# A change to a kernel

A Trainium2 kernel in Tile for eight cores. Each change is traced through the code before it is run; then its result is given, and at the end why.

## The inputs

From the reference program:

~~~python
D_MODEL = 1024
BATCH = 1
SEQ = 1024
DEPTH = 1
CHUNK = 64
Q_BLOCK = 128
HEAD_DIM = 64
SB_HEADS = D_MODEL // 256
SB_WIDTH = SB_HEADS * HEAD_DIM
RET_HEADS = D_MODEL // 128
RET_WIDTH = RET_HEADS * HEAD_DIM
CONV_WIDTH = D_MODEL - SB_WIDTH - RET_WIDTH
CONV_KERNEL = 31
D_FF = 4 * D_MODEL
EPS = 1e-6
ROPE_BASE = 10000.0
IN_COLS = 3 * SB_WIDTH + 4 * RET_WIDTH + 2 * CONV_WIDTH
kernel_name = "hybrid_sb_retention_conformer_block"
_first_inputs = setup_float32
_narrow_inputs = setup_float32
_drawn_inputs = setup_float32
def setup_float32(seed: int = 0) -> dict:
    key = jax.random.key(0)
    ks = jax.random.split(key, 16)
    f32 = jnp.float32
    nrm = lambda k, shape, s: jax.random.normal(k, shape, f32) * s
    return {
        "x": nrm(ks[0], (BATCH, SEQ, D_MODEL), 1.0),
        "mix_norm_g": 1.0 + nrm(ks[1], (DEPTH, D_MODEL), 0.02),
        "w_in": nrm(ks[2], (DEPTH, D_MODEL, IN_COLS), D_MODEL ** -0.5),
        "sb_q_norm_g": 1.0 + nrm(ks[3], (DEPTH, HEAD_DIM), 0.02),
        "sb_k_norm_g": 1.0 + nrm(ks[4], (DEPTH, HEAD_DIM), 0.02),
        "ret_norm_g": 1.0 + nrm(ks[5], (DEPTH, RET_WIDTH), 0.02),
        "conv_pw_b": nrm(ks[6], (DEPTH, 2 * CONV_WIDTH), 0.02),
        "conv_dw_w": nrm(ks[7], (DEPTH, CONV_KERNEL, CONV_WIDTH), CONV_KERNEL ** -0.5),
        "conv_dw_b": nrm(ks[8], (DEPTH, CONV_WIDTH), 0.02),
        "conv_ln_g": 1.0 + nrm(ks[9], (DEPTH, CONV_WIDTH), 0.02),
        "conv_ln_b": nrm(ks[10], (DEPTH, CONV_WIDTH), 0.02),
        "w_out": nrm(ks[11], (DEPTH, D_MODEL, D_MODEL), D_MODEL ** -0.5),
        "mlp_norm_g": 1.0 + nrm(ks[12], (DEPTH, D_MODEL), 0.02),
        "w_ff1": nrm(ks[13], (DEPTH, D_MODEL, D_FF), D_MODEL ** -0.5),
        "w_ff2": nrm(ks[14], (DEPTH, D_FF, D_MODEL), D_FF ** -0.5),
    }
def setup_float32(seed=0):
    import zlib
    import numpy as np
    out = dict(_first_inputs(seed))
    spreads = {}
    factors = {'mix_norm_g': 2.794,
     'sb_q_norm_g': 34.904,
     'sb_k_norm_g': 43.478,
     'ret_norm_g': 18.833,
     'conv_pw_b': 8.0,
     'conv_dw_b': 15.591,
     'conv_ln_g': 64.0,
     'conv_ln_b': 64.0,
     'mlp_norm_g': 10.447}
    for name, (base, spread) in spreads.items():
        noise = np.random.default_rng([zlib.crc32(name.encode()), seed]).standard_normal(out[name].shape)
        drawn = base * np.exp(spread * noise) if base else spread * noise
        out[name] = __import__('jax').numpy.asarray(drawn.astype(out[name].dtype))
    for name, factor in factors.items():
        out[name] = (out[name] * factor).astype(out[name].dtype)
    return out
def setup_float32(seed=0):
    out = dict(_narrow_inputs(seed))
    wider = {'sb_q_norm_g': 10.31,
     'sb_k_norm_g': 11.25,
     'ret_norm_g': 3.67,
     'conv_ln_g': 4.12,
     'conv_ln_b': 4.04}
    for name, times in wider.items():
        mean = out[name].mean()
        out[name] = (mean + times * (out[name] - mean)).astype(out[name].dtype)
    return out
def setup_float32(seed=0):
    import zlib
    import numpy as np
    out = dict(_drawn_inputs(seed))
    spreads = {}
    factors = {}
    for name, (base, spread) in spreads.items():
        noise = np.random.default_rng([zlib.crc32(name.encode()), seed]).standard_normal(out[name].shape)
        drawn = base * np.exp(spread * noise) if base else spread * noise
        out[name] = __import__('jax').numpy.asarray(drawn.astype(out[name].dtype))
    for name, factor in factors.items():
        out[name] = (out[name] * factor).astype(out[name].dtype)
    return out
def setup_inputs():
    return {k: jnp.asarray(v).astype(jnp.bfloat16) for k, v in setup_float32(0).items()}
~~~

## The kernel

This version passes the check below. Lines that stand in the diff are not repeated here, as marked.

~~~python
from contextlib import ExitStack
import numpy as np
import ml_dtypes
from concourse import bass, mybir
BF = mybir.dt.bfloat16
F32 = mybir.dt.float32
# ... lines 7 to 13 stand in the diff
def _tables():
    bf = ml_dtypes.bfloat16
    T = 1024
    p = np.arange(64)
    inv = 1.0 / (10000.0 ** np.linspace(0.0, 1.0, 32))
    ang = np.arange(T)[None, :] * inv[p // 2][:, None]
    scale = np.concatenate([np.ones(64), np.full(64, 0.125)])[:, None]
    rot_c = np.concatenate([np.cos(ang)] * 2) * scale
    rot_s = np.concatenate([np.sin(ang)] * 2) * scale
    rot = np.stack([rot_c, rot_s], axis=1)
    ident = np.eye(128)
    perm = np.zeros((128, 128))
    for i in range(64):
        perm[2 * i + 1, 2 * i] = -1.0
        perm[2 * i, 2 * i + 1] = 1.0
    i = np.arange(128)
    tri = (i[:, None] > i[None, :]).astype(float)
    ones = np.ones((128, 128))
    mean64 = np.zeros((128, 128))
    mean64[:64, :64] = 1.0 / 64
    mean64[64:, 64:] = 1.0 / 64
    mats = np.stack([ident, perm, tri, ones, mean64, ones / 1024.0, ones / 256.0], axis=1)
    diag = (i[:, None] < i[None, :]).astype(float)
    m0 = np.stack([diag, np.zeros((128, 128))], axis=1)
    m1 = np.stack([np.ones((128, 128)), diag], axis=1)
    masks = np.stack([m0, m1] * 4)
    dec = np.zeros((8, 128, 2, 128))
    sc = np.zeros((8, 128, 4), np.float32)
    for h in range(8):
        lg = np.log(1.0 - 2.0 ** (-5.0 - h))
        rel = i[None, :] - i[:, None]
        dec[h, :, 0] = np.where(rel >= 0, np.exp(lg * np.maximum(rel, 0)), 0.0)
        dec[h, :, 1] = np.exp(lg * (i + 1.0))[None, :]
# ... lines 47 to 53 stand in the diff
    x = ins["x"][0]
    w_in = ins["w_in"][0]
    w_out = ins["w_out"][0]
# ... lines 57 to 118 stand in the diff
            SP.dma_start(out=wo_h[:, :, two, :], in_=w_out[0:256, :].rearrange("(h p) d -> p h d", p=64))
        SP.dma_start(out=wo[:, 8:10, :], in_=w_out[768:1024, :].rearrange("(s p) d -> p s d", p=128))
# ... lines 121 to 263 stand in the diff
                cs = slice((4 * h + c) * 128, (4 * h + c) * 128 + 128)
                PE.matmul(m[:, c * 128 : c * 128 + 128], lhsT=rk[:, cs], rhs=rq[:, cs], start=True, stop=True)
            V.tensor_tensor(
# ... lines 267 to 313 stand in the diff
            s0 = (j // 2) * 128
            t = bank()
            PE.matmul(t[:, s0:512], lhsT=tri, rhs=sp[j][:, s0:512], start=True, stop=True)
            if S is not None:
# ... lines 318 to 324 stand in the diff
            if j:
# ... lines 326 to 405 stand in the diff
                d = 4 * g + q
                o = m[:, q * 128 : q * 128 + 128]
                for n, s in enumerate((8, 9, 0, 1, 2, 3, 4, 5, 6, 7)):
                    r = ycv[:, s - 8, :] if s >= 8 else every[:, s, :]
# ... lines 410 to 450 stand in the diff
            fin = fin_all[:, 8 * c0 : 8 * c1].rearrange("p (r f) -> p r f", r=8)
            with tc.collective(replica_groups=GROUP, shared_outs=[fin], sems=1) as cc:
                (recv,) = cc.sems
                inc = cc.remote_dma_broadcast_einops(fin, yo[:, c0:c1], remote_sem=recv, repeat="R p f -> S p R f")
                cc.wait_inc(recv, inc, acquire=[fin])
            SP.dma_start(out=out_v[:, :, c0:c1], in_=fin)
~~~

## The check

Each version is built for the chip and then run in the instruction-level simulator with its race detector on. The run must end, and the outputs must be finite and agree with the reference within bounds. A version can fail by a data race, a semaphore race, a deadlock, NaN or inf, wrong values, a read of memory that it has not written, or a refusal by the build. The simulator fills memory that was never written with NaN and refuses most reads of bytes that still belong to an earlier tile. Tile gives a tile its slot at its first write; tiles of one tag take their slots in the order in which the code first writes them, while other ready work may be reordered; a deadlock over slots is found when the kernel is built.

## Change 1, to the kernel above

~~~diff
--- before.py
+++ after.py
@@ -7,7 +7,6 @@
 AF = mybir.ActivationFunctionType
 OP = mybir.AluOpType
 GROUP = [list(range(8))]
-PAD = 32
 EPS = 1e-6
 def input_shard_spec():
     return {}
@@ -47,7 +46,14 @@
         sc[h, :, 0] = np.exp(lg * (127.0 - i))
         sc[h, :, 1] = np.exp(lg * 128.0)
         sc[h, :, 2] = 0.0 if h == 0 else 1.0
-    return rot.astype(bf), mats.astype(bf), masks.astype(bf), dec.astype(bf), sc
+    lo, hi = np.float32(EPS).astype(bf), None
+    hi = (np.float32(EPS) - lo.astype(np.float32)).astype(bf)
+    epsm = np.zeros((128, 2, 128))
+    epsm[:, 0, :] = lo.astype(np.float64) / 1024.0
+    epsm[:, 1, :] = hi.astype(np.float64) / 1024.0
+    mats = np.concatenate([mats, epsm], axis=1)
+    core = np.concatenate([masks, dec], axis=2)
+    return rot.astype(bf), mats.astype(bf), core.astype(bf), sc
 def kernel(tc, ins, outs):
     nc = tc.nc
     V, A, G, PE, SP = nc.vector, nc.scalar, nc.gpsimd, nc.tensor, nc.sync
@@ -57,62 +63,79 @@
     w_ff1 = ins["w_ff1"][0]
     w_ff2 = ins["w_ff2"][0]
     out = outs[0][0]
-    rot_d, mats_d, masks_d, dec_d, sc_d = [
-        nc.inline_tensor(t, name=n)
-        for t, n in zip(_tables(), ("t_rot", "t_mats", "t_masks", "t_dec", "t_sc"))
+    rot_d, mats_d, core_d, sc_d = [
+        nc.inline_tensor(t, name=n) for t, n in zip(_tables(), ("t_rot", "t_mats", "t_core", "t_sc"))
     ]
     pid = nc.partition_id()
     par = pid % 2
     hid = pid // 2
+    prev = (pid + 7) % 8
+    HI = slice(64, 128)
+    LO = slice(0, 64)
     with ExitStack() as stack:
-        pp = stack.enter_context(tc.psum_pool(name="ps", bufs=8))
-        late = stack.enter_context(tc.sbuf_pool(name="keep", bufs=1))
-        early = ExitStack()
-        sb = early.enter_context(tc.sbuf_pool(name="early", bufs=1))
+        pp = stack.enter_context(tc.psum_pool(name="ps", bufs=1))
+        sb = stack.enter_context(tc.sbuf_pool(name="keep", bufs=1))
         def bank(dtype=F32):
-            return pp.tile([128, 512 if dtype == F32 else 1024], dtype, tag="bank", name="bank")
+            return pp.tile([128, 512 if dtype == F32 else 1024], dtype, tag="bank", name="bank", bufs=6)
+        def acc():
+            return pp.tile([128, 512], F32, tag="acc", name="acc", bufs=2)
+        def tile(name, shape, dtype=BF, **kw):
+            return sb.tile(shape, dtype, name=name, **kw)
+        def slot(tag, name, shape, dtype=BF):
+            return sb.tile(shape, dtype, tag=tag, name=name)
+        class Arena:
+            def __init__(self, tag):
+                self.t, self.n = slot(tag, "a_" + tag, [128, 4096]), 0
+            def take(self, shape, dtype=BF):
+                n = int(np.prod(shape[1:])) * (2 if dtype == F32 else 1)
+                ap = self.t[0 : shape[0], self.n : self.n + n]
+                self.n += n
+                assert self.n <= 4096
+                if dtype == F32:
+                    ap = ap.bitcast(F32)
+                if len(shape) == 3:
+                    ap = ap.rearrange("p (a b) -> p a b", a=shape[1])
+                return ap
+        m1, m2, m3, m4, m5, m6, m7 = [Arena(t) for t in ("s_w24", "s_w25", "s_w26", "s_w27", "s_f", "s_y", "s_w12")]
+        w_src = w_in.rearrange("(k p) c -> p k c", p=128)
+        wr_src = w_in[:, 768:2816].rearrange("(k p) (c r e) -> p k c r e", p=128, c=4, e=64)
+        ws_src = w_in[:, 0:768].rearrange("(k p) (c r e) -> p k c r e", p=128, c=3, e=64)
+        xT = slot("s_x", "xT", [128, 8, 1024])
+        wg = slot("s_w", "wg", [128, 8, 8, 64])
+        vga = tile("vga", [16, 128])
+        vec = tile("vec", [128, 128])
+        mats = tile("mats", [128, 9, 128])
+        G.dma_start(out=mats[:], in_=mats_d[:])
+        G.dma_start(out=vga[0:8, :], in_=ins["mix_norm_g"][0].rearrange("(k p) -> k p", p=128))
+        G.dma_start(out=vga[8:16, :], in_=ins["mlp_norm_g"][0].rearrange("(k p) -> k p", p=128))
+        for k in range(8):
+            SP.dma_start(out=wg[:, k, 0:4, :], in_=wr_src[:, k, :, bass.ds(pid, 1), :].squeeze(2))
+            A.dma_start(out=wg[:, k, 4:6, :], in_=ws_src[:, k, 1:3, bass.ds(hid, 1), :].squeeze(2))
+            if k in (0, 1, 2, 4):
+                ks = slice(k, (1, 2, 4, 4, 8)[k])
+                A.dma_start(out=wg[:, ks, 6, :], in_=ws_src[:, ks, 0, bass.ds(hid, 1), :].squeeze(2))
+            SP.dma_start(out=xT[:, k, :], in_=x[:, k * 128 : (k + 1) * 128], transpose=True)
+        V.memset(vec[:], 0.0)
+        G.dma_start(out=vec[0:62, :], in_=ins["conv_dw_w"][0].rearrange("t (k p) -> (t k) p", p=128))
+        G.dma_start(out=vec[96:100, :], in_=ins["conv_pw_b"][0].rearrange("(k p) -> k p", p=128))
+        G.dma_start(out=vec[100:102, :], in_=ins["conv_dw_b"][0].rearrange("(k p) -> k p", p=128))
+        G.dma_start(out=vec[102:104, :], in_=ins["conv_ln_g"][0].rearrange("(k p) -> k p", p=128))
+        G.dma_start(out=vec[104:106, :], in_=ins["conv_ln_b"][0].rearrange("(k p) -> k p", p=128))
+        G.dma_start(out=vec[106:107, 64:128], in_=ins["sb_q_norm_g"][:])
+        G.dma_start(out=vec[107:108, 64:128], in_=ins["sb_k_norm_g"][:])
+        G.dma_start(out=vec[108:109, 0:64], in_=ins["ret_norm_g"][:, bass.ds(pid * 64, 64)])
+        core = tile("core", [128, 4, 128])
+        A.dma_start(out=core[:], in_=core_d[bass.ds(pid, 1)][0])
+        sc = tile("sc", [128, 4], F32)
+        A.dma_start(out=sc[:], in_=sc_d[bass.ds(pid, 1)][0])
         A.preload_act_table_set("natural_log_exp_and_others")
-        w_raw = sb.tile([128, 8, 448], BF, name="w_raw")
-        w_src = w_in.rearrange("(k p) c -> p k c", p=128)
-        cols = (
-            (0, 768, pid), (64, 1280, pid), (128, 2304, pid), (192, 256, hid),
-            (256, 1792, pid), (320, 512, hid), (384, 0, hid),
-        )
-        xT = sb.tile([128, 8, PAD + 1024], BF, name="xT")
-        V.memset(xT[:, :, 0:PAD], 0.0)
-        vec = sb.tile([91, 128], BF, name="vec")
-        V.memset(vec[64:91, :], 0.0)
-        mats = late.tile([128, 7, 128], BF, name="mats")
-        for half in range(2):
-            for o, base, idx in cols:
-                A.dma_start(
-                    out=w_raw[:, 4 * half : 4 * half + 4, o : o + 64],
-                    in_=w_src[:, 4 * half : 4 * half + 4, bass.ds(base + idx * 64, 64)],
-                )
-        G.dma_start(out=mats[:], in_=mats_d[:])
-        for n, (key, rows) in enumerate((("mix_norm_g", 0), ("mlp_norm_g", 8))):
-            G.dma_start(out=vec[rows : rows + 8, :], in_=ins[key][0].rearrange("(k p) -> k p", p=128))
-        G.dma_start(out=vec[16:20, :], in_=ins["conv_pw_b"][0].rearrange("(k p) -> k p", p=128))
-        G.dma_start(out=vec[20:22, :], in_=ins["conv_dw_b"][0].rearrange("(k p) -> k p", p=128))
-        G.dma_start(out=vec[22:24, :], in_=ins["conv_ln_g"][0].rearrange("(k p) -> k p", p=128))
-        G.dma_start(out=vec[24:26, :], in_=ins["conv_ln_b"][0].rearrange("(k p) -> k p", p=128))
-        G.dma_start(out=vec[26:88, :], in_=ins["conv_dw_w"][0].rearrange("t (k p) -> (t k) p", p=128))
-        G.dma_start(out=vec[88:89, 64:128], in_=ins["sb_q_norm_g"][:])
-        G.dma_start(out=vec[89:90, 64:128], in_=ins["sb_k_norm_g"][:])
-        G.dma_start(out=vec[90:91, 0:64], in_=ins["ret_norm_g"][:, bass.ds(pid * 64, 64)])
-        for k in range(8):
-            SP.dma_start(out=xT[:, k, PAD:], in_=x[:, k * 128 : (k + 1) * 128], transpose=True)
-        rot = sb.tile([128, 2, 1024], BF, name="rot")
-        G.dma_start(out=rot[:], in_=rot_d[:])
-        masks = sb.tile([128, 2, 128], BF, name="masks")
-        G.dma_start(out=masks[:], in_=masks_d[bass.ds(pid, 1)][0])
-        dec = sb.tile([128, 2, 128], BF, name="dec")
-        G.dma_start(out=dec[:], in_=dec_d[bass.ds(pid, 1)][0])
-        sc = late.tile([128, 4], F32, name="sc")
-        G.dma_start(out=sc[:], in_=sc_d[bass.ds(pid, 1)][0])
-        w_cv = late.tile([128, 8, 512], BF, name="w_cv")
+        w_cv = slot("s_cv", "w_cv", [128, 8, 512])
         SP.dma_start(out=w_cv[:], in_=w_src[:, :, 2816:3328])
-        wo = late.tile([128, 10, 1024], BF, name="wo")
+        rot = m7.take([128, 2, 1024])
+        SP.dma_start(out=rot[:], in_=rot_d[:])
+        masks, dec = core[:, 0:2, :], core[:, 2:4, :]
+        ident, perm, tri, ones, mean64, mean1024, mean256, eps_hi, eps_lo = [mats[:, n, :] for n in range(9)]
+        wo = tile("wo", [128, 10, 1024])
         SP.dma_start(out=wo[0:64, 0:8, :], in_=w_out[256:768, :].rearrange("(s p) d -> p s d", p=64))
         wo_h = wo[64:128, 0:8, :].rearrange("p (h two) d -> p h two d", two=2)
         for two in range(2):
@@ -121,143 +144,168 @@
         w1_src = w_ff1.rearrange("(k p) f -> p k f", p=128)
         w2_src = w_ff2.rearrange("(k p) d -> p k d", p=128)
         w1 = []
-        def load_w1(pool, c):
-            w1.append(pool.tile([128, 8, 512], BF, name=f"w1_{c}"))
-            SP.dma_start(out=w1[c][:], in_=w1_src[:, :, c * 512 : (c + 1) * 512])
-        for c in range(4):
-            load_w1(late, c)
-        ident, perm, tri, ones, mean64, mean1024, mean256 = [mats[:, n, :] for n in range(7)]
+        for c in range(2):
+            w1.append(tile(f"w1_{c}", [128, 8, 512])[:])
+            SP.dma_start(out=w1[c], in_=w1_src[:, :, c * 512 : (c + 1) * 512])
+        eps = tile("eps", [128, 1], F32)
+        V.memset(eps[:], EPS)
         vps = bank(BF)
-        PE.transpose(vps[:, 0:91], vec[0:91, :], ident[0:91, 0:91])
-        cv = sb.tile([128, 91], F32, name="cv")
-        V.tensor_copy(cv[:], vps[:, 0:91])
-        eps = late.tile([128, 1], F32, name="eps")
-        V.memset(eps[:], EPS)
-        mix_g, mlp_g = cv[:, 0:8], cv[:, 8:16]
-        gq = late.tile([128, 4], F32, name="gq")
-        V.tensor_scalar(gq[:, 0:1], cv[:, 88:89], 0.125, None, op0=OP.mult)
-        V.tensor_scalar(gq[:, 1:3], cv[:, 18:20], -1.0, None, op0=OP.mult)
-        V.tensor_scalar(gq[:, 3:4], cv[:, 90:91], 0.5, None, op0=OP.mult)
-        wg = w_raw
-        for k in range(8):
-            V.tensor_scalar(wg[:, k, :], w_raw[:, k, :], mix_g[:, k : k + 1], None, op0=OP.mult)
-        sq = sb.tile([128, 1, 1024], BF, name="sq")
-        for k in range(8):
-            if k == 0:
-                V.tensor_tensor(sq[:, 0, :], xT[:, k, PAD:], xT[:, k, PAD:], OP.mult)
-            else:
-                sqk = sb.tile([128, 1024], BF, name="sqk", bufs=2)
-                V.tensor_tensor(sqk[:], xT[:, k, PAD:], xT[:, k, PAD:], OP.mult)
-                V.tensor_tensor(sq[:, 0, :], sq[:, 0, :], sqk[:], OP.add)
-        x_blk = xT[:, :, PAD:].rearrange("p k (s a t) -> p k s a t", a=2, t=128)
-        xq = []
-        for k in range(8):
-            xq.append(sb.tile([128, 512], BF, name="xq", bufs=4))
-            V.tensor_copy(
-                xq[k][:].rearrange("p (s a t) -> p s a t", a=1, t=128), x_blk[:, k, :, bass.ds(par, 1), :]
-            )
+        PE.transpose(vps[:, 0:16], vga[:, :], ident[0:16, 0:16])
+        gv = tile("gv", [128, 16], F32)
+        V.tensor_copy(gv[:], vps[:, 0:16])
+        mix_g, mlp_g = gv[:, 0:8], gv[:, 8:16]
+        x_blk = xT[:].rearrange("p k (s a t) -> p k s a t", a=2, t=128)
+        xq = slot("s_xq", "xq", [128, 8, 512])
+        sqs = m3.take([128, 1024])
+        sqks = [m3.take([128, 1024]) for _ in range(2)]
+        p_v = [acc(), acc()]
         p_rqk = [bank(), bank()]
         p_gk = [bank(), bank()]
         p_q = bank()
-        p_v = [bank(), bank()]
-        def proj_k(k):
+        for k in range(8):
+            V.tensor_scalar(wg[:, k, 0:7, :], wg[:, k, 0:7, :], mix_g[:, k : k + 1], None, op0=OP.mult)
+            V.tensor_copy(
+                xq[:, k, :].rearrange("p (s a t) -> p s a t", a=1, t=128), x_blk[:, k, :, bass.ds(par, 1), :]
+            )
+            if k == 0:
+                A.activation(sqs[:], xT[:, 0, :], AF.Square)
+            else:
+                sqk = sqks[k % 2]
+                A.activation(sqk[:], xT[:, k, :], AF.Square)
+                V.tensor_tensor(sqs[:], sqs[:], sqk[:], OP.add)
             for h in range(2):
-                xs = xT[:, k, PAD + 512 * h : PAD + 512 * h + 512]
-                PE.matmul(p_gk[h][:], lhsT=wg[:, k, 128:256], rhs=xs, start=k == 0, stop=k == 7)
-            PE.matmul(p_q[64:128, :], lhsT=wg[:, k, 384:448], rhs=xq[k][:], start=k == 0, stop=k == 7)
+                xs = xT[:, k, 512 * h : 512 * h + 512]
+                PE.matmul(p_gk[h][:], lhsT=wg[:, k, 3:5, :], rhs=xs, start=k == 0, stop=k == 7)
+            PE.matmul(p_q[HI, :], lhsT=wg[:, k, 6, :], rhs=xq[:, k, :], start=k == 0, stop=k == 7)
             for h in range(2):
-                xs = xT[:, k, PAD + 512 * h : PAD + 512 * h + 512]
-                PE.matmul(p_rqk[h][:], lhsT=wg[:, k, 0:128], rhs=xs, start=k == 0, stop=k == 7)
+                xs = xT[:, k, 512 * h : 512 * h + 512]
+                PE.matmul(p_rqk[h][:], lhsT=wg[:, k, 0:2, :], rhs=xs, start=k == 0, stop=k == 7)
             for b in range(8):
                 PE.matmul(
                     p_v[b // 4][:, (b % 4) * 128 : (b % 4) * 128 + 128],
-                    lhsT=xT[:, k, PAD + b * 128 : PAD + b * 128 + 128],
-                    rhs=wg[:, k, 256:384],
+                    lhsT=xT[:, k, b * 128 : b * 128 + 128],
+                    rhs=wg[:, k, 2:6:3, :],
                     start=(k == 0 and b % 4 == 0),
                     stop=True,
                     skip_group_check=True,
                 )
-        for k in range(8):
-            proj_k(k)
-        rs = sb.tile([128, PAD + 1024], F32, name="rs")
-        V.memset(rs[:, 0:PAD], 1.0)
+        vpb = bank(BF)
+        PE.transpose(vpb[:, 0:128], vec[:, :], ident)
+        cv = tile("cv", [128, 128], F32)
+        V.tensor_copy(cv[:], vpb[:, 0:128])
+        cdw, pw_b, dw_b, ln_g, ln_b = cv[:, 0:62], cv[:, 96:100], cv[:, 100:102], cv[:, 102:104], cv[:, 104:106]
+        sbq_g, sbk_g, ret_g = cv[HI, 106:107], cv[HI, 107:108], cv[LO, 108:109]
+        npg = tile("npg", [128, 2], F32)
+        V.tensor_scalar(npg[:], pw_b[:, 2:4], -1.0, None, op0=OP.mult)
+        V.tensor_scalar(sbq_g, sbq_g, 0.125, None, op0=OP.mult)
+        diag = [slot(f"s_dg{c}", f"diag{c}", [128, 31, 128]) for c in range(2)]
+        cdw_v = cdw.rearrange("p (t c) -> p t c", c=2)
+        for c in range(2):
+            G.tensor_tensor(
+                diag[c][:], ident.unsqueeze(1).broadcast_to([128, 31, 128]),
+                cdw_v[:, :, c : c + 1].broadcast_to([128, 31, 128]), OP.mult,
+            )
+        rs = m1.take([128, 1024], F32)
+        sqq = m5.take([128, 512])
+        V.tensor_copy(
+            sqq[:].rearrange("p (s a t) -> p s a t", a=1, t=128),
+            sqs[:].rearrange("p (s a t) -> p s a t", a=2, t=128)[:, :, bass.ds(par, 1), :],
+        )
         for h in range(2):
             ms = bank()
-            PE.matmul(ms[:], lhsT=mean1024, rhs=sq[:, 0, 512 * h : 512 * h + 512], start=True, stop=True)
-            lt = sb.tile([128, 512], F32, name="lt", bufs=2)
+            PE.matmul(ms[:], lhsT=mean1024, rhs=sqs[:, 512 * h : 512 * h + 512], start=True, stop=True)
+            lt = tile("lt", [128, 512], F32, bufs=2)
             A.activation(lt[:], ms[:], AF.Ln, bias=eps[:])
-            A.activation(rs[:, PAD + 512 * h : PAD + 512 * h + 512], lt[:], AF.Exp, scale=-0.5)
+            A.activation(rs[:, 512 * h : 512 * h + 512], lt[:], AF.Exp, scale=-0.5)
         msn = bank()
         for b in range(8):
-            PE.matmul(msn[:, b : b + 1], lhsT=sq[:, 0, b * 128 : b * 128 + 128], rhs=mean1024[:, 0:1], start=b == 0, stop=True, skip_group_check=True)
-        rsn = sb.tile([128, 8], F32, name="rsn")
+            PE.matmul(msn[:, b : b + 1], lhsT=sqs[:, b * 128 : b * 128 + 128], rhs=mean1024[:, 0:1], start=b == 0, stop=True, skip_group_check=True)
+        rsn = tile("rsn", [128, 8], F32)
         A.activation(rsn[:], msn[:, 0:8], AF.Ln, bias=eps[:])
         A.activation(rsn[:], rsn[:], AF.Exp, scale=-0.5)
-        rs_blk = rs[:, PAD:].rearrange("p (s a t) -> p s a t", a=2, t=128)
-        HI = slice(64, 128)
-        LO = slice(0, 64)
-        qk0 = sb.tile([128, 1536], BF, name="qk0")
-        for h in range(2):
-            V.tensor_tensor(qk0[HI, 512 * h : 512 * h + 512], p_gk[h][HI, :], rs[HI, PAD + 512 * h : PAD + 512 * h + 512], OP.mult)
-        V.tensor_tensor(
-            qk0[HI, 1024:1536].rearrange("p (s a t) -> p s a t", a=1, t=128),
-            p_q[HI, :].rearrange("p (s a t) -> p s a t", a=1, t=128),
-            rs_blk[HI, :, bass.ds(par, 1), :],
-            OP.mult,
-        )
-        qk2 = sb.tile([128, 1536], BF, name="qk2")
-        V.tensor_tensor(qk2[HI, :], qk0[HI, :], qk0[HI, :], OP.mult)
-        qk_n = sb.tile([128, 1536], BF, name="qk_n")
+        e2 = tile("e2", [128, 1], F32)
+        V.memset(e2[:], EPS * EPS)
+        qk2 = m2.take([128, 1536])
+        qk_n = m2.take([128, 1536])
+        srcs = [p_gk[0], p_gk[1], p_q]
         for c in range(3):
-            m = bank()
-            rinv = sb.tile([128, 512], F32, name="rinv", bufs=2)
+            A.activation(qk2[HI, 512 * c : 512 * c + 512], srcs[c][HI, :], AF.Square)
+        for c in range(3):
+            m = bank()
             cs = slice(512 * c, 512 * c + 512)
-            PE.matmul(m[HI, :], lhsT=mean64[HI, HI], rhs=qk2[HI, cs], start=True, stop=True)
-            lt = sb.tile([128, 512], F32, name="lt", bufs=2)
-            A.activation(lt[HI, :], m[HI, :], AF.Ln, bias=eps[HI, :])
+            sx = sqs[:, cs] if c < 2 else sqq[:]
+            PE.matmul(m[HI, :], lhsT=eps_hi[:, 0:64], rhs=sx, start=True, stop=False)
+            PE.matmul(m[HI, :], lhsT=eps_lo[:, 0:64], rhs=sx, start=False, stop=False)
+            PE.matmul(m[HI, :], lhsT=mean64[HI, HI], rhs=qk2[HI, cs], start=False, stop=True)
+            lt = tile("lt", [128, 512], F32, bufs=2)
+            rinv = tile("rinv", [128, 512], F32, bufs=2)
+            A.activation(lt[HI, :], m[HI, :], AF.Ln, bias=e2[HI, :])
             A.activation(rinv[HI, :], lt[HI, :], AF.Exp, scale=-0.5)
-            gsc = cv[HI, 89:90] if c < 2 else gq[HI, 0:1]
-            V.scalar_tensor_tensor(qk_n[HI, cs], qk0[HI, cs], gsc, rinv[HI, :], op0=OP.mult, op1=OP.mult)
+            gsc = sbk_g if c < 2 else sbq_g
+            V.scalar_tensor_tensor(qk_n[HI, cs], srcs[c][HI, :], gsc, rinv[HI, :], op0=OP.mult, op1=OP.mult)
         kn = qk_n[HI, 0:1024]
         qn = qk_n[HI, 1024:1536]
-        v = sb.tile([128, 8, 128], BF, name="v")
+        rqk = m7.take([128, 1024])
+        for h in range(2):
+            V.tensor_tensor(rqk[:, 512 * h : 512 * h + 512], p_rqk[h][:], rs[:, 512 * h : 512 * h + 512], OP.mult)
+        rg = m2.take([64, 1024])
+        for h in range(2):
+            V.tensor_tensor(rg[:, 512 * h : 512 * h + 512], p_gk[h][LO, :], rs[LO, 512 * h : 512 * h + 512], OP.mult)
+        v = m3.take([128, 8, 128])
         for b in range(8):
             V.tensor_scalar(v[:, b, :], p_v[b // 4][:, (b % 4) * 128 : (b % 4) * 128 + 128], rsn[:, b : b + 1], None, op0=OP.mult)
-        sp, nl = [None] * 8, [None] * 8
+        xc = m5.take([128, 8, 160])
+        V.tensor_copy(xc[:, :, 32:160], xT[:, :, bass.ds(pid * 128, 128)])
+        V.tensor_copy(xc[:, :, 0:32], xT[:, :, bass.ds(prev * 128 + 96, 32)])
+        rsc = tile("rsc", [128, 160], F32)
+        V.tensor_copy(rsc[:, 32:160], rs[:, bass.ds(pid * 128, 128)])
+        V.tensor_copy(rsc[:, 0:32], rs[:, bass.ds(prev * 128 + 96, 32)])
+        xo = tile("xo", [128, 8, 128])
+        G.tensor_copy(xo[:], xc[:, :, 32:160])
+        xcg = m5.take([128, 8, 160])
+        V.tensor_tensor(xcg[:], xc[:], mix_g.unsqueeze(2).broadcast_to([128, 8, 160]), OP.mult)
+        sp_all = slot("s_w22", "sp_all", [128, 8, 512])
+        nl_all = slot("s_w23", "nl_all", [128, 8, 512])
+        sp = [sp_all[:, j, :] for j in range(8)]
+        nl = [nl_all[:, j, :] for j in range(8)]
         for j in range(7, -1, -1):
             s0 = (j // 2) * 128
             z = bank()
             PE.matmul(z[:, s0:512], lhsT=kn[:, j * 128 : j * 128 + 128], rhs=qn[:, s0:512], start=True, stop=True)
-            sp[j] = sb.tile([128, 512], BF, name=f"sp{j}")
-            nl[j] = sb.tile([128, 512], BF, name=f"nl{j}")
             A.activation(sp[j][:, s0:512], z[:, s0:512], AF.Softplus)
             A.activation(nl[j][:, s0:512], z[:, s0:512], AF.Softplus, scale=-1.0)
-            V.tensor_tensor(sp[j][:, s0 : s0 + 128], sp[j][:, s0 : s0 + 128], masks[:, j % 2, :], OP.mult)
-        rg = sb.tile([64, 1024], BF, name="rg")
-        for h in range(2):
-            V.tensor_tensor(rg[:, 512 * h : 512 * h + 512], p_gk[h][LO, :], rs[LO, PAD + 512 * h : PAD + 512 * h + 512], OP.mult)
-        rgp = sb.tile([64, 1024], F32, name="rgp")
+            G.tensor_tensor(sp[j][:, s0 : s0 + 128], sp[j][:, s0 : s0 + 128], masks[:, j % 2, :], OP.mult)
+        rgp = m1.take([64, 1024], F32)
         A.activation(rgp[:], rg[:], AF.Softplus, scale=-1.0)
-        rqk = sb.tile([128, 1024], BF, name="rqk")
-        for h in range(2):
-            V.tensor_tensor(rqk[:, 512 * h : 512 * h + 512], p_rqk[h][:], rs[:, PAD + 512 * h : PAD + 512 * h + 512], OP.mult)
-        rt1 = sb.tile([128, 1024], BF, name="rt1")
-        G.tensor_tensor(rt1[:], rqk[:], rot[:, 0, :], OP.mult)
-        rt2 = sb.tile([128, 1024], BF, name="rt2")
+        pa, pg = bank(), bank()
+        for dst, off in ((pg, 256), (pa, 0)):
+            for c in range(2):
+                for k in range(8):
+                    PE.matmul(dst[:, 160 * c : 160 * c + 160], lhsT=w_cv[:, k, off + c * 128 : off + c * 128 + 128], rhs=xcg[:, k, :], start=k == 0, stop=k == 7)
+        gcv = tile("gcv", [128, 2, 160], F32)
+        acv = tile("acv", [128, 2, 160], F32)
+        rsc_b = rsc[:].unsqueeze(1).broadcast_to([128, 2, 160])
+        V.tensor_tensor(gcv[:], pg[:, 0:320].rearrange("p (c t) -> p c t", c=2), rsc_b, OP.mult)
+        for c in range(2):
+            A.activation(gcv[:, c, :], gcv[:, c, :], AF.Softplus, scale=-1.0, bias=npg[:, c : c + 1])
+        V.tensor_tensor(acv[:], pa[:, 0:320].rearrange("p (c t) -> p c t", c=2), rsc_b, OP.mult)
+        rt1 = m7.take([128, 1024])
+        V.tensor_tensor(rt1[:], rqk[:], rot[:, 0, :], OP.mult)
+        rt2 = tile("rt2", [128, 1024])
         for h in range(2):
             m = bank()
             PE.matmul(m[:], lhsT=perm, rhs=rqk[:, 512 * h : 512 * h + 512], start=True, stop=True)
             V.tensor_tensor(rt2[:, 512 * h : 512 * h + 512], m[:], rot[:, 1, 512 * h : 512 * h + 512], OP.mult)
-        rq = sb.tile([64, 1024], BF, name="rq")
-        rk = sb.tile([64, 1024], BF, name="rk")
+        rq = m4.take([64, 1024])
+        rk = m4.take([64, 1024])
+        V.tensor_tensor(rk[:], rt1[HI, :], rt2[HI, :], OP.add)
         V.tensor_tensor(rq[:], rt1[LO, :], rt2[LO, :], OP.add)
-        V.tensor_tensor(rk[:], rt1[HI, :], rt2[HI, :], OP.add)
-        qd = sb.tile([64, 1024], BF, name="qd")
-        V.tensor_tensor(
-            qd[:].rearrange("p (c t) -> p c t", c=8), rq[:].rearrange("p (c t) -> p c t", c=8),
-            dec[LO, 1:2, :].broadcast_to([64, 8, 128]), OP.mult,
-        )
-        aT = sb.tile([128, 8, 128], BF, name="aT")
+        mk = bank(BF)
+        for c in range(8):
+            PE.transpose(mk[:, c * 64 : c * 64 + 64], rk[:, c * 128 : c * 128 + 128], ident[LO, LO])
+        kd = m5.take([128, 8, 64])
+        V.tensor_scalar(kd[:].rearrange("p c d -> p (c d)"), mk[:, 0:512], sc[:, 0:1], None, op0=OP.mult)
+        aT = m4.take([128, 8, 128])
         for h in range(2):
             m = bank()
             for c in range(4):
@@ -267,47 +315,36 @@
                 aT[:, 4 * h : 4 * h + 4, :], m[:].rearrange("p (c t) -> p c t", c=4),
                 dec[:, 0:1, :].broadcast_to([128, 4, 128]), OP.mult,
             )
-        mk = bank(BF)
-        for c in range(8):
-            PE.transpose(mk[:, c * 64 : c * 64 + 64], rk[:, c * 128 : c * 128 + 128], ident[LO, LO])
-        kd = sb.tile([128, 8, 64], BF, name="kd")
-        V.tensor_scalar(kd[:].rearrange("p c d -> p (c d)"), mk[:, 0:512], sc[:, 0:1], None, op0=OP.mult)
+        qd = m4.take([64, 1024])
+        V.tensor_tensor(
+            qd[:].rearrange("p (c t) -> p c t", c=8), rq[:].rearrange("p (c t) -> p c t", c=8),
+            dec[LO, 1:2, :].broadcast_to([64, 8, 128]), OP.mult,
+        )
         mkv = bank()
         for c in range(7):
             PE.matmul(mkv[LO, c * 64 : c * 64 + 64], lhsT=kd[:, c, :], rhs=v[:, c, 0:64], start=True, stop=True)
-        st = sb.tile([64, 8, 64], BF, name="st")
-        stf = [None] + [sb.tile([64, 64], F32, name=f"stf{c}") for c in range(1, 8)]
+        st = m5.take([64, 8, 64])
+        stf = [None] + [tile(f"stf{c}", [64, 64], F32) for c in range(1, 8)]
         V.tensor_copy(stf[1][:], mkv[LO, 0:64])
         for c in range(2, 8):
             V.scalar_tensor_tensor(stf[c][:], stf[c - 1][:], sc[LO, 1:2], mkv[LO, (c - 1) * 64 : c * 64], op0=OP.mult, op1=OP.add)
         for c in range(1, 8):
             G.tensor_copy(st[:, c, :], stf[c][:])
-        snd = late.tile([128, 8, 128], BF, name="snd")
-        V.memset(snd[HI, :, :], 0.0)
-        ro2 = sb.tile([64, 1024], BF, name="ro2")
-        rgt = sb.tile([64, 1024], BF, name="rgt")
-        rgs = sb.tile([64, 1024], BF, name="rgs")
-        mo = [bank(), bank()]
-        for h in range(2):
-            rri = sb.tile([64, 512], F32, name="rri")
-            yr = sb.tile([64, 512], F32, name="yr")
-            hs = slice(512 * h, 512 * h + 512)
+        snd = tile("snd", [128, 8, 128])
+        G.memset(snd[HI, :, :], 0.0)
+        mo = [acc(), acc()]
+        for h in range(2):
             for c in range(4):
                 cc = 4 * h + c
                 o = mo[h][LO, c * 128 : c * 128 + 128]
                 PE.matmul(o, lhsT=v[:, cc, 0:64], rhs=aT[:, cc, :], start=True, stop=cc == 0)
                 if cc:
                     PE.matmul(o, lhsT=st[:, cc, :], rhs=qd[:, cc * 128 : cc * 128 + 128], start=False, stop=True)
-            A.activation(ro2[:, hs], mo[h][LO, :], AF.Square)
-            m = bank()
-            PE.matmul(m[LO, :], lhsT=mean64[LO, LO], rhs=ro2[:, hs], start=True, stop=True)
-            lt = sb.tile([128, 512], F32, name="lt", bufs=2)
-            A.activation(lt[LO, :], m[LO, :], AF.Ln, bias=eps[LO, :])
-            A.activation(rri[:], lt[LO, :], AF.Exp, scale=-0.5)
-            A.activation(rgt[:, hs], rgp[:, hs], AF.Exp, scale=-1.0)
-            V.tensor_tensor(rgs[:, hs], rgt[:, hs], rg[:, hs], OP.mult)
-            V.scalar_tensor_tensor(yr[:], mo[h][LO, :], cv[LO, 90:91], rri[:], op0=OP.mult, op1=OP.mult)
-            V.tensor_tensor(snd[LO, 4 * h : 4 * h + 4, :].rearrange("p b t -> p (b t)"), yr[:], rgs[:, hs], OP.mult)
+        hcv = tile("hcv", [128, 2, 160])
+        A.activation(gcv[:], gcv[:], AF.Exp, scale=-1.0)
+        for c in range(2):
+            V.scalar_tensor_tensor(hcv[:, c, :], acv[:, c, :], pw_b[:, c : c + 1], gcv[:, c, :], op0=OP.add, op1=OP.mult)
+        V.tensor_scalar(hcv[:, :, 0:32], hcv[:, :, 0:32], sc[:, 2:3], None, op0=OP.mult)
         S = None
         po = bank()
         for j in range(7, -1, -1):
@@ -318,7 +355,7 @@
                 s1 = ((j + 1) // 2) * 128
                 PE.matmul(t[:, s1:512], lhsT=ones, rhs=S[:, s1:512], start=False, stop=True, skip_group_check=True)
             PE.matmul(t[:, s0:512], lhsT=ident, rhs=nl[j][:, s0:512], start=False, stop=True, skip_group_check=True)
-            wt = sb.tile([128, 512], BF, name="wt", bufs=3)
+            wt = tile("wt", [128, 512], bufs=3)
             A.activation(wt[:, s0:512], t[:, s0:512], AF.Exp, scale=-1.0)
             V.tensor_tensor(wt[:, s0 : s0 + 128], wt[:, s0 : s0 + 128], masks[:, j % 2, :], OP.mult)
             PE.matmul(po[HI, s0:512], lhsT=v[:, j, 64:128], rhs=wt[:, s0:512], start=j == 7, stop=True, skip_group_check=True)
@@ -326,80 +363,71 @@
                 if S is None:
                     S = sp[j]
                 else:
-                    S2 = sb.tile([128, 512], BF, name="S", bufs=3)
+                    S2 = tile("S", [128, 512], bufs=3)
                     s1 = ((j + 1) // 2) * 128
                     if s1 > s0:
                         V.tensor_copy(S2[:, s0:s1], sp[j][:, s0:s1])
                     V.tensor_tensor(S2[:, s1:512], S[:, s1:512], sp[j][:, s1:512], OP.add)
                     S = S2
+        ro2 = m6.take([64, 1024])
+        rgt = m6.take([64, 1024])
+        rgs = m6.take([64, 1024])
+        for h in range(2):
+            rri = tile("rri", [64, 512], F32)
+            yr = tile("yr", [64, 512], F32)
+            hs = slice(512 * h, 512 * h + 512)
+            A.activation(ro2[:, hs], mo[h][LO, :], AF.Square)
+            m = bank()
+            PE.matmul(m[LO, :], lhsT=mean64[LO, LO], rhs=ro2[:, hs], start=True, stop=True)
+            lt = tile("lt", [128, 512], F32, bufs=2)
+            A.activation(lt[LO, :], m[LO, :], AF.Ln, bias=eps[LO, :])
+            A.activation(rri[:], lt[LO, :], AF.Exp, scale=-0.5)
+            A.activation(rgt[:, hs], rgp[:, hs], AF.Exp, scale=-1.0)
+            V.tensor_tensor(rgs[:, hs], rgt[:, hs], rg[:, hs], OP.mult)
+            V.scalar_tensor_tensor(yr[:], mo[h][LO, :], ret_g, rri[:], op0=OP.mult, op1=OP.mult)
+            V.tensor_tensor(snd[LO, 4 * h : 4 * h + 4, :].rearrange("p b t -> p (b t)"), yr[:], rgs[:, hs], OP.mult)
         V.tensor_copy(
             snd[HI, :, :].rearrange("p (s a) t -> p s a t", a=2)[:, :, bass.ds(par, 1), :],
             po[HI, :].rearrange("p (s a t) -> p s a t", a=1, t=128),
         )
-        xc = sb.tile([128, 8, 160], BF, name="xc")
-        G.tensor_copy(xc[:], xT[:, :, bass.ds(pid * 128, 160)])
-        rsc = sb.tile([128, 160], F32, name="rsc")
-        G.tensor_copy(rsc[:], rs[:, bass.ds(pid * 128, 160)])
-        wcg = w_cv
-        for k in range(8):
-            V.tensor_scalar(wcg[:, k, :], w_cv[:, k, :], mix_g[:, k : k + 1], None, op0=OP.mult)
-        hcv = sb.tile([128, 2, 160], F32, name="hcv")
-        acv = sb.tile([128, 2, 160], F32, name="acv")
-        for c in range(2):
-            pa, pg = bank(), bank()
-            for dst, off in ((pa, 0), (pg, 256)):
-                for k in range(8):
-                    PE.matmul(dst[:, 0:160], lhsT=wcg[:, k, off + c * 128 : off + c * 128 + 128], rhs=xc[:, k, :], start=k == 0, stop=k == 7)
-            V.tensor_tensor(acv[:, c, :], pa[:, 0:160], rsc[:], OP.mult)
-            V.tensor_tensor(hcv[:, c, :], pg[:, 0:160], rsc[:], OP.mult)
-            V.tensor_scalar(hcv[:, c, :], hcv[:, c, :], cv[:, 18 + c : 19 + c], -80.0, op0=OP.add, op1=OP.max)
-            A.activation(hcv[:, c, :], hcv[:, c, :], AF.Exp, scale=-1.0)
-            V.tensor_scalar(hcv[:, c, :], hcv[:, c, :], 1.0, None, op0=OP.add)
-            V.reciprocal(hcv[:, c, :], hcv[:, c, :])
-            V.scalar_tensor_tensor(hcv[:, c, :], acv[:, c, :], cv[:, 16 + c : 17 + c], hcv[:, c, :], op0=OP.add, op1=OP.mult)
-            V.tensor_scalar(hcv[:, c, 0:PAD], hcv[:, c, 0:PAD], sc[:, 2:3], None, op0=OP.mult)
-        cacc = sb.tile([128, 2, 128], F32, name="cacc")
-        for c in range(2):
-            V.tensor_scalar(cacc[:, c, :], hcv[:, c, 2 : 130], cv[:, 26 + c : 27 + c], cv[:, 20 + c : 21 + c], op0=OP.mult, op1=OP.add)
-            for tap in range(1, 31):
-                V.scalar_tensor_tensor(
-                    cacc[:, c, :], hcv[:, c, 2 + tap : 130 + tap], cv[:, 26 + 2 * tap + c : 27 + 2 * tap + c], cacc[:, c, :],
-                    op0=OP.mult, op1=OP.add,
-                )
-        c16 = sb.tile([128, 2, 128], BF, name="c16")
-        V.tensor_copy(c16[:], cacc[:])
-        mm = bank()
-        for c in range(2):
-            PE.matmul(mm[:, 0:128], lhsT=mean256, rhs=c16[:, c, :], start=c == 0, stop=c == 1)
-        for c in range(2):
-            V.tensor_tensor(cacc[:, c, :], cacc[:, c, :], mm[:, 0:128], OP.subtract)
-        V.tensor_tensor(c16[:], cacc[:], cacc[:], OP.mult)
-        mv = bank()
-        for c in range(2):
-            PE.matmul(mv[:, 0:128], lhsT=mean256, rhs=c16[:, c, :], start=c == 0, stop=c == 1)
-        crs = sb.tile([128, 128], F32, name="crs")
-        A.activation(crs[:], mv[:, 0:128], AF.Ln, bias=eps[:])
-        A.activation(crs[:], crs[:], AF.Exp, scale=-0.5)
-        ycv = late.tile([128, 2, 128], BF, name="ycv")
-        cth = sb.tile([128, 2, 128], F32, name="cth")
-        for c in range(2):
-            V.tensor_tensor(cacc[:, c, :], cacc[:, c, :], crs[:], OP.mult)
-            V.tensor_scalar(cacc[:, c, :], cacc[:, c, :], cv[:, 22 + c : 23 + c], cv[:, 24 + c : 25 + c], op0=OP.mult, op1=OP.add)
-            V.tensor_scalar(cth[:, c, :], cacc[:, c, :], -80.0, None, op0=OP.max)
-            A.activation(cth[:, c, :], cth[:, c, :], AF.Exp, scale=-1.0)
-            V.tensor_scalar(cth[:, c, :], cth[:, c, :], 1.0, None, op0=OP.add)
-            V.reciprocal(cth[:, c, :], cth[:, c, :])
-            V.tensor_tensor(ycv[:, c, :], cacc[:, c, :], cth[:, c, :], OP.mult)
-        every = late.tile([128, 8, 128], BF, name="every")
-        G.tensor_copy(every[:, 0, 0:8], xT[:, :, PAD])
+        every = tile("every", [128, 8, 128])
+        G.tensor_copy(every[:, 0, 0:8], xT[:, :, 0])
         with tc.collective(replica_groups=GROUP, shared_outs=[every[:]], sems=1) as cc:
             (recv,) = cc.sems
             inc = cc.remote_dma_broadcast_einops(every[:], snd[:], remote_sem=recv, rearrange="R P S F -> S P R F")
+            cps = bank()
+            for c in range(2):
+                for tap in range(31):
+                    PE.matmul(cps[:, c * 128 : c * 128 + 128], lhsT=diag[c][:, tap, :], rhs=hcv[:, c, 2 + tap : 130 + tap], start=tap == 0, stop=tap == 30)
+            cacc = tile("cacc", [128, 2, 128], F32)
+            c16 = tile("c16", [128, 2, 128])
+            for c in range(2):
+                V.tensor_scalar(cacc[:, c, :], cps[:, c * 128 : c * 128 + 128], dw_b[:, c : c + 1], None, op0=OP.add)
+            V.tensor_copy(c16[:], cacc[:])
+            mm = bank()
+            for c in range(2):
+                PE.matmul(mm[:, 0:128], lhsT=mean256, rhs=c16[:, c, :], start=c == 0, stop=c == 1)
+            V.tensor_tensor(cacc[:], cacc[:], mm[:, 0:128].unsqueeze(1).broadcast_to([128, 2, 128]), OP.subtract)
+            V.tensor_tensor(c16[:], cacc[:], cacc[:], OP.mult)
+            mv = bank()
+            for c in range(2):
+                PE.matmul(mv[:, 0:128], lhsT=mean256, rhs=c16[:, c, :], start=c == 0, stop=c == 1)
+            crs = tile("crs", [128, 128], F32)
+            A.activation(crs[:], mv[:, 0:128], AF.Ln, bias=eps[:])
+            A.activation(crs[:], crs[:], AF.Exp, scale=-0.5)
+            ycv = tile("ycv", [128, 2, 128])
+            cth = tile("cth", [128, 2, 128], F32)
+            V.tensor_tensor(cacc[:], cacc[:], crs[:].unsqueeze(1).broadcast_to([128, 2, 128]), OP.mult)
+            for c in range(2):
+                V.tensor_scalar(cacc[:, c, :], cacc[:, c, :], ln_g[:, c : c + 1], ln_b[:, c : c + 1], op0=OP.mult, op1=OP.add)
+            V.tensor_scalar(cth[:], cacc[:], -43.0, None, op0=OP.max)
+            A.activation(cth[:], cth[:], AF.Exp, scale=-1.0)
+            A.activation(cth[:], cth[:], AF.Ln, bias=1.0)
+            A.activation(cth[:], cth[:], AF.Exp, scale=-1.0)
+            V.tensor_tensor(ycv[:], cacc[:], cth[:], OP.mult)
             cc.wait_inc(recv, inc, acquire=[every[:]])
-        xo = late.tile([128, 8, 128], BF, name="xo")
-        G.tensor_copy(xo[:], xT[:, :, bass.ds(pid * 128 + PAD, 128)])
-        x2T = late.tile([128, 8, 128], BF, name="x2T")
-        hT = late.tile([128, 8, 128], BF, name="hT")
+        x2T = tile("x2T", [128, 8, 128])
+        hT = tile("hT", [128, 8, 128])
         for g in range(2):
             m = bank()
             for q in range(4):
@@ -410,41 +438,45 @@
                     PE.matmul(o, lhsT=wo[:, s, d * 128 : d * 128 + 128], rhs=r, start=n == 0, stop=n == 9)
                 V.tensor_tensor(x2T[:, d, :], o, xo[:, d, :], OP.add)
                 V.tensor_scalar(hT[:, d, :], x2T[:, d, :], mlp_g[:, d : d + 1], None, op0=OP.mult)
-        early.close()
-        sb = stack.enter_context(tc.sbuf_pool(name="ffn", bufs=1, reuse_waits="tile"))
-        for c in (4, 5, 6, 7):
-            load_w1(sb, c)
+        def load1(t, c0, c1):
+            SP.dma_start(out=t, in_=w1_src[:, :, c0 * 512 : c1 * 512])
+        w1.append(slot("s_w12", "w1_2", [128, 8, 512])[:])
+        load1(w1[2], 2, 3)
+        w1xt = slot("s_x", "w1_x", [128, 8, 1024])
+        load1(w1xt[:], 3, 5)
+        w1 += [w1xt[:, :, 0:512], w1xt[:, :, 512:1024]]
+        for tag, c in (("s_w", 5), ("s_xq", 6), ("s_cv", 7)):
+            w1.append(slot(tag, f"w1_{c}", [128, 8, 512])[:])
+            load1(w1[c], c, c + 1)
         w2 = []
         for c in range(8):
-            w2.append(sb.tile([128, 4, 1024], BF, name=f"w2_{c}"))
+            w2.append(slot(f"s_w2{c}" if c > 1 else f"s_dg{c}", f"w2_{c}", [128, 4, 1024]))
             SP.dma_start(out=w2[c][:], in_=w2_src[:, 4 * c : 4 * c + 4, :])
-        fT = late.tile([128, 32, 128], BF, name="fT")
+        fT = slot("s_f", "fT", [128, 32, 128])
         for f4 in range(8):
             m = bank()
             for q in range(4):
-                f = 4 * f4 + q
                 for k in range(8):
                     PE.matmul(m[:, q * 128 : q * 128 + 128], lhsT=w1[f4][:, k, q * 128 : q * 128 + 128], rhs=hT[:, k, :], start=k == 0, stop=k == 7)
-            fr = sb.tile([128, 512], F32, name="fr", bufs=2)
+            fr = tile("lt", [128, 512], F32, bufs=2)
             A.activation(fr[:], m[:], AF.Relu)
             V.scalar_tensor_tensor(fT[:, 4 * f4 : 4 * f4 + 4, :].rearrange("p a b -> p (a b)"), m[:], 0.0, fr[:], op0=OP.max, op1=OP.mult)
         mx = bank(BF)
         for d in range(8):
             PE.transpose(mx[:, d * 128 : d * 128 + 128], x2T[:, d, :], ident)
-        x2n = sb.tile([128, 1024], BF, name="x2n")
+        ybuf = slot("s_y", "ybuf", [128, 4, 1024])
+        x2n, junk, yo = ybuf[:, 0, :], ybuf[:, 1, :], ybuf[:, 2, :]
         V.tensor_copy(x2n[:], mx[:])
-        junk = sb.tile([128, 1024], BF, name="junk")
-        ss = sb.tile([128, 2], F32, name="ss")
+        ss = tile("ss", [128, 2], F32)
         A.activation(junk[:], x2n[:], AF.Square, accum_out=ss[:, 0:1])
         V.tensor_scalar(ss[:, 1:2], ss[:, 0:1], 1.0 / 1024.0, EPS, op0=OP.mult, op1=OP.add)
-        r2 = sb.tile([128, 1], F32, name="r2")
+        r2 = tile("r2", [128, 1], F32)
         V.reciprocal(r2[:], ss[:, 1:2])
-        yo = sb.tile([128, 1024], BF, name="yo")
         out_v = out.rearrange("(r p) d -> p r d", p=128)
-        fin_all = sb.tile([128, 8192], BF, name="fin_all")
+        fin_all = slot("s_x", "fin_all", [128, 8192])
         bounds = [0, 512, 768, 1024]
         for c0, c1 in zip(bounds[:-1], bounds[1:]):
-            m = bank()
+            m = acc()
             for f in range(32):
                 PE.matmul(m[:, 0 : c1 - c0], lhsT=fT[:, f, :], rhs=w2[f // 4][:, f % 4, c0:c1], start=f == 0, stop=f == 31)
             V.scalar_tensor_tensor(yo[:, c0:c1], m[:, 0 : c1 - c0], r2[:], x2n[:, c0:c1], op0=OP.mult, op1=OP.add)
~~~

### Trace

1. Hunks in order.
   - Tables: `PAD` goes; `mats` grows to nine matrices; `masks` and `dec` merge into `core`.
   - Pools: one PSUM pool with tags `bank` (6) and `acc` (2); one SBUF pool with shared tags and seven `Arena` tiles.
   - Loads: `wg` becomes `[128, 8, 8, 64]`; `vga`, `vec`, `core` and `rot` are loaded anew; `xT` loses its pad.
   - Projection: one loop does scaling, `xq`, squares and matmuls.
   - q/k norm: works on unscaled PSUM, with epsilon added through PE.
   - Convolution: built from `diag` matmuls on PE, part of it inside the collective block.
   - FFN: weights reuse tags `s_w12`, `s_x`, `s_w`, `s_xq`, `s_cv`, `s_dg*`, `s_w2*`; `fin_all` takes `s_x`.

2. Weight columns. `wr_src` splits 2048 columns as 4×8×64: c = 0, 1, 2, 3 starts at 768, 1280, 1792, 2304, so `wg` 0 to 3 are rq, rk, rv, rg. `ws_src` 1:3 gives sk and sv in 4 and 5, and 0 gives sq in 6. `3:5` is rg, sk; `0:2` is rq, rk; `2:6:3` picks 2 and 5, rv and sv. Each matches the removed `cols`. For `ks`: k=0 gives 0:1, k=1 gives 1:2, k=2 gives 2:4, k=4 gives 4:8, so all eight sq chunks are written. Index 7 is unwritten, but scaling stops at `0:7`.
   The three-dimensional `lhsT` and `rhs` cover 128 elements each; the two runs of `rhs` step 192, an ordinary free-dimension pattern.

3. Vectors. `vec` is memset whole, then rows 0–61, 96–105 and 106–108 are loaded. After the transpose `cv[HI, 106]`, `cv[HI, 107]` and `cv[LO, 108]` hold the q, k and retention gains. `pw_b` is columns 96–99, with `npg` the negated gate half. `vga` rows 0–15 are both loaded before its transpose. No unwritten byte is read.

4. Arena sums, in BF elements of 4096. m1: 2048+2048. m2: 1536+1536+1024. m3: 1024+2048+1024. m4: 4×1024. m5: 512+1280+1280+512+512 = 4096. m6: 3072. m7: 2048+1024+1024. Every assertion holds and pieces are disjoint. `qk2` and `qk_n` are written and read at HI only; `rg`, `rgp`, `rq`, `rk` and `qd` at 0–63 only.

5. Does SBUF still fit? Tags: `s_x` 16 KiB, `s_w`, `s_xq`, `s_cv` 24, `s_dg` 16, `s_w22`–`s_w27` 48, `s_f`, `s_y`, `s_w12` 24, in all 128 KiB. `wo` 20 and `w1_0`, `w1_1` 16 bring 164 KiB = 167936 bytes.
   The rest: mats 2304, core 1024, vec, vga, cv, gv 1088, rt2 2048, lt 4096, rinv 4096, wt 3072, S 3072, then xo, snd, every, x2T, hT 10240, rsc 640, gcv and acv 2560, hcv 640, rri and yr 4096, cacc 1024, c16, crs, ycv 1536, cth 1024, stf 1792. That is 44352.
   Seven small tiles (eps, sc, e2, npg, rsn, ss, r2) padded to 32 bytes add 224. The total is 212512. The Trainium skill's SBUF page gives about 208 KiB usable, about 212,800 bytes. It fits with about 300 to spare, a thin margin.

6. Can six `bank` slots stall? First writes: vps, p_gk×2, p_q, p_rqk×2 fill six. `vpb` needs vps's slot, freed by the `gv` copy. `ms` takes vpb's slot after the `cv` copy; then ms, msn and three `m` pass through one slot. None of those needs p_gk, p_q or p_rqk freed. The `qk_n`, `rqk` and `rg` instructions then free five, needing no new bank. z, pa and pg follow with room. `acc`: p_v frees after `v`, then mo takes both, read last at `yr`; the final `m = acc()` tiles come after. With slots drawn from those free, no cycle appears.

7. Is the epsilon algebra right? The old value is p·rs·(rs²·mean p² + eps)^-½ = p·(mean p² + eps/rs²)^-½, and 1/rs² = mean x² + eps. The two matrices contribute eps·sum x²/1024 and `e2` contributes EPS². `sqq` selects the parity blocks for c=2. The three matmuls run start True, False, False over the same 512 columns on HI. The K=128 and K=64 matmuls share row groups 64–127, so they are not the disjoint row tiles the Trainium skill's PSUM page warns of; MATMULs also finish in program order there.

8. Halo. `xc[:, :, 0:32]` reads `prev * 128 + 96`: core 0 reads 992–1023, core 1 reads 96–127, core 7 reads 864–895. All are in bounds. Core 0's wrong halo is finite and multiplied by `sc[:, 2:3]` = 0. `rsc` matches. `xcg` carries mix_g in place of `wcg`.

9. Convolution. `diag[c][p, t, j]` is ident times weight 2t+c, so a matmul gives weight times `hcv[2+tap : 130+tap]`; tap 30 ends at 160. In `cps`, c=1's start clears bits but not c=0's finished data. The gate is exp(-softplus(-(g+b))), a sigmoid. For silu, exp(43) ≈ 4.7e18 stays finite, then ln and exp(-) give the sigmoid; below -43 the product is negligible. `hcv` is now bf16, rounding of the size already present in `c16`.

10. Engine rules. GpSimd gets `diag`, sp masks, `xo` and the snd memset, all SBUF. Each VectorE operation has at most one PSUM tensor; two-SBUF inputs share a start quadrant (`rt1[HI]`, `rt2[HI]`). The bf16 banks receive transposes only, even and aligned.

11. Reuse. w1_x waits for xT, whose last printed reader is the `every` copy. w1_2 follows m7, w2_0 and w2_1 follow `cps`, w2_4 follows `rgp`, and fT follows st. Could a peer write `fin_all` while this core's PE still reads w1_x in the same 16 KiB? `shared_outs=[fin]` names the tile, so the slot waits for w1_x's readers (f4 = 3, 4), and the collective's ready signals hold the peers back. No wait cycle: nothing in f4 = 3, 4 depends on `fin`.

12. Weighing. No certain fault appears. Thinnest spots are the about 300 spare bytes and the three-dimensional matmul operands. The riskiest new access is the remote write into `fin_all` over w1_x, closed by `shared_outs=[fin]` on the `s_x` tile. The forecast is a pass.

Verdict before the run: it passes the check (chance of passing: 77 in 100).

### Result

The version passed the check.

## Why change 1 passed

A near version produced NaN or inf:

~~~text
concourse.bass_interp.WorkerFailure: Worker process crashed during simulation: 1 (exit code 1), 2 (exit code 1), 3 (exit code 1), 4 (exit code 1), 5 (exit code 1), 6 (exit code 1), 7 (exit code 1), 8 (exit code 1)
Worker 1 raised bass_rust.NonfiniteError: bank_325 has 256 nan elements, 1.5625%
(The other workers' errors are in this exception's `raised`, and on stderr.)
~~~

From that version to this one:

~~~diff
--- before.py
+++ after.py
@@ -116,5 +116,5 @@
                 A.dma_start(out=wg[:, ks, 6, :], in_=ws_src[:, ks, 0, bass.ds(hid, 1), :].squeeze(2))
             SP.dma_start(out=xT[:, k, :], in_=x[:, k * 128 : (k + 1) * 128], transpose=True)
-        V.memset(vec[64:128, :], 0.0)
+        V.memset(vec[:], 0.0)
         G.dma_start(out=vec[0:62, :], in_=ins["conv_dw_w"][0].rearrange("t (k p) -> (t k) p", p=128))
         G.dma_start(out=vec[96:100, :], in_=ins["conv_pw_b"][0].rearrange("(k p) -> k p", p=128))
@@ -421,5 +421,5 @@
             for c in range(2):
                 V.tensor_scalar(cacc[:, c, :], cacc[:, c, :], ln_g[:, c : c + 1], ln_b[:, c : c + 1], op0=OP.mult, op1=OP.add)
-            V.tensor_scalar(cth[:], cacc[:], -80.0, None, op0=OP.max)
+            V.tensor_scalar(cth[:], cacc[:], -43.0, None, op0=OP.max)
             A.activation(cth[:], cth[:], AF.Exp, scale=-1.0)
             A.activation(cth[:], cth[:], AF.Ln, bias=1.0)
~~~

The place closest to breaking is the transpose of the whole vector tile, `PE.transpose(vpb[:, 0:128], vec[:, :], ident)`. The loads fill rows 0–61, all of 96–105, and halves of rows 106–108. Everything else in `vec` needs the memset.

In the near version, `V.memset(vec[64:128, :], 0.0)` starts two rows too late. Rows 62 and 63 are written by nothing, and the simulator fills such bytes with NaN. Two rows of 128 values give 256 NaN, and 256 / (128 × 128) = 1.5625%, exactly the message's figures. The message gives only the name `bank`, but this transpose reads the two unwritten rows on every core, and its output is 128 by 128, so `bank_325` fits `vpb` with columns 62 and 63 bad. The other differing line, `-80.0` against `-43.0`, acts on `cth` far later and has no part in filling `vpb`, and the run shown does not test that line by itself. `V.memset(vec[:], 0.0)` covers the gap; it stands before the loads, so it does not wipe them.

The check's text says that unwritten memory holds NaN; the message shows that a NaN in an intermediate tile can already stop the run. `cdw` stops at column 61 and the other slices start at 96, so past the copy into `cv` the NaN columns feed no printed consumer; the run stopped at the bank itself.

The epsilon matmuls on `m[HI, :]`, the halo zeroed by `sc[:, 2:3]`, and the slot reuse behind `shared_outs=[fin]` also held in the simulator, which settles nothing about a chip.

The trace in hindsight. The forecast was right. Step 3 decided the place that broke in the near version: "`vec` is memset whole, then rows 0–61, 96–105 and 106–108 are loaded". It did not single out rows 62 and 63 among the rows that only the memset writes (62–95 and 109–127). The recount gives 212512 bytes in step 5, with about 300 to spare under about 212,800, and 4096 elements for m5 in step 4. The pass settles, for build and simulator, step 5's thin margin and step 6's slot order. Step 12 ranked the `fin_all` write over `w1_x` as riskiest; the only failing run shown broke at `vec` instead. Steps 6 and 11 rested partly on how Tile frees slots and holds back peers.

To carry over. When small loads are packed into one tile that is then transposed whole, list the rows that each load fills and check that a memset covers every remaining row, including gaps whose columns are only copied along and never used.
